# A change to a kernel

A Trainium2 kernel in Tile. Each change is traced through the code before it is run; then its result is given, and at the end why.

## The inputs

From the reference program:

~~~python
D_MODEL = 1024
BATCH = 1
SEQ = 256
DEPTH = 2
GRID_W = 64
CTX_LEN = 256
HEAD_DIM = 64
EPS = 1e-6
ROPE_BASE = 10000.0
ROPE_PAIRS = HEAD_DIM // 4
Q_BLOCK = 128
DA_HEADS = 4
DA_QK = 2 * HEAD_DIM
DA_V = 2 * HEAD_DIM
GLA_HEADS = 4
GLA_DK = 64
GLA_DV = 128
GLA_RANK = 16
GLA_TAU = 16.0
GLA_CHUNK = 64
NA_HEADS = 8
NA_DIM = 64
NA_KR = 8
NA_KC = 16
BR_W = 512
D_FF = 4 * D_MODEL
IN_SPLITS = (DA_HEADS * DA_QK, DA_HEADS * DA_QK, DA_HEADS * DA_V,
             GLA_HEADS * GLA_DK, GLA_HEADS * GLA_DK, GLA_HEADS * GLA_DV, GLA_HEADS * GLA_DV, 2 * GLA_RANK,
             NA_HEADS * NA_DIM, NA_HEADS * NA_DIM, NA_HEADS * NA_DIM,
             D_MODEL, D_MODEL, D_MODEL)
N_IN = sum(IN_SPLITS)
kernel_name = "hybrid_diffattn_gla_natten_prefix_block"
_drawn_inputs = setup_inputs
def setup_inputs(seed: int = 0) -> dict:
    key = jax.random.key(seed)
    ks = jax.random.split(key, 32)
    f32 = jnp.float32
    nrm = lambda k, shape, s: jax.random.normal(k, shape, f32) * s
    d = D_MODEL
    return {
        'x': nrm(ks[0], (BATCH, SEQ, d), 1.0),
        'c': nrm(ks[1], (BATCH, d), 1.0),
        'ctx': nrm(ks[2], (BATCH, CTX_LEN, d), 1.0),
        'c_ctx': nrm(ks[3], (d,), 1.0),
        'w_mod': nrm(ks[4], (DEPTH, d, 6 * d), 0.5 * d ** -0.5),
        'b_mod': nrm(ks[5], (DEPTH, 6 * d), 0.02),
        'norm1_g': 1.0 + nrm(ks[6], (DEPTH, d), 0.02),
        'norm2_g': 1.0 + nrm(ks[7], (DEPTH, d), 0.02),
        'w_in': nrm(ks[8], (DEPTH, d, N_IN), d ** -0.5),
        'da_qn_g': 1.0 + nrm(ks[9], (DEPTH, HEAD_DIM), 0.02),
        'da_kn_g': 1.0 + nrm(ks[10], (DEPTH, HEAD_DIM), 0.02),
        'da_lambda': nrm(ks[11], (DEPTH, 4, HEAD_DIM), 0.1),
        'da_subln_g': 1.0 + nrm(ks[12], (DEPTH, DA_V), 0.02),
        'gla_a2': nrm(ks[13], (DEPTH, 2, GLA_RANK, GLA_HEADS * GLA_DK), GLA_RANK ** -0.5),
        'gla_a_b': nrm(ks[14], (DEPTH, 2, GLA_HEADS * GLA_DK), 0.1),
        'gla_gn_g': 1.0 + nrm(ks[15], (DEPTH, GLA_DV), 0.02),
        'na_qn_g': 1.0 + nrm(ks[16], (DEPTH, NA_DIM), 0.02),
        'na_kn_g': 1.0 + nrm(ks[17], (DEPTH, NA_DIM), 0.02),
        'na_rpb': nrm(ks[18], (DEPTH, NA_HEADS, 2 * NA_KR - 1, 2 * NA_KC - 1), 0.02),
        'w_br_da': nrm(ks[19], (DEPTH, BR_W, d), BR_W ** -0.5),
        'w_br_gla': nrm(ks[20], (DEPTH, BR_W, d), BR_W ** -0.5),
        'w_br_na': nrm(ks[21], (DEPTH, BR_W, d), BR_W ** -0.5),
        'w_out': nrm(ks[22], (DEPTH, d, d), d ** -0.5),
        'w_ff1': nrm(ks[23], (DEPTH, d, D_FF), d ** -0.5),
        'w_ff2': nrm(ks[24], (DEPTH, D_FF, d), D_FF ** -0.5),
    }
def setup_inputs(seed=0):
    import zlib
    import numpy as np
    out = dict(_drawn_inputs(seed))
    spreads = {}
    factors = {'norm1_g': 7.971,
     'norm2_g': 4.484,
     'da_qn_g': 8.0,
     'da_kn_g': 8.0,
     'da_lambda': 4.294,
     'da_subln_g': 64.0,
     'gla_a_b': 7.927,
     'gla_gn_g': 8.0,
     'na_qn_g': 8.0,
     'na_kn_g': 8.0,
     'na_rpb': 64.0}
    for name, (base, spread) in spreads.items():
        noise = np.random.default_rng([zlib.crc32(name.encode()), seed]).standard_normal(out[name].shape)
        drawn = base * np.exp(spread * noise) if base else spread * noise
        out[name] = __import__('jax').numpy.asarray(drawn.astype(out[name].dtype))
    for name, factor in factors.items():
        out[name] = (out[name] * factor).astype(out[name].dtype)
    return out
~~~

## The kernel

This version passes the check below. Parts that the changes do not touch are left out, as marked.

~~~python
import math
from contextlib import ExitStack
import numpy as np
import concourse.bacc as bacc
import concourse.bass as bass
import concourse.tile as tile
from concourse import bass_utils, mybir
from concourse.masks import make_identity
F32 = mybir.dt.float32
F32R = mybir.dt.float32r
I32 = mybir.dt.int32
U8 = mybir.dt.uint8
AF = mybir.ActivationFunctionType
ALU = mybir.AluOpType
AX = mybir.AxisListType
P = 128
D = 1024
KT = D // P
T = 256
NTOK = 512
DEPTH = 2
HD = 64
NH8 = 8
FF = 4 * D
EPS = 1e-6
GRID_W = 64
NA_KC = 16
NA_KR = 8
OFF_DQ, OFF_DK, OFF_DV = 0, 512, 1024
OFF_GQ, OFF_GV, OFF_GG, OFF_GA = 1536, 2048, 2560, 3072
OFF_NQ, OFF_NK, OFF_NV = 3104, 3616, 4128
OFF_GATE = (4640, 5664, 6688)
RS = -1.0 / 8192.0
SA_BMOD, SA_N1, SA_N2, SA_W = 0, 48, 56, 64
SB_GQ, SB_GQP, SB_GK, SB_GKP = 0, 64, 128, 192
SB_LAM, SB_AB, SB_A2 = 256, 512, 1024
SB_SUB, SB_GN, SB_NQ, SB_NK, SB_W = 1536, 1537, 1538, 1539, 1540
NU, NRAW, NW = 58, 2, 3
DMA_US, DMA_LAT = 2.9, 2.2
def build(nc, tc, ctx, a):
    V, S, G, PE, SP = nc.vector, nc.scalar, nc.gpsimd, nc.tensor, nc.sync
    MULT, ADD, SUB = ALU.mult, ALU.add, ALU.subtract
    ALL = [0, 1, 2, 3]
    uid = [0]
    def nm(s):
        uid[0] += 1
        return f"{s}_{uid[0]}"
    ctx.enter_context(tc.manual_schedule())
    cpool = ctx.enter_context(tc.tile_pool(name="cpool", bufs=1))
    pool = ctx.enter_context(tc.tile_pool(name="pool", bufs=1))
    ppool = ctx.enter_context(tc.tile_pool(name="ppool", bufs=1, space=bass.MemoryType.PSUM))
    def const(name, shape, dtype=F32):
        return cpool.tile(shape, dtype, name=name, tag=name)
    def u(name, dtype=F32):
        return pool.tile([P, 512], dtype, name=nm(name), tag="u", bufs=NU)
    def small(name, shape, bufs=2):
        return pool.tile(list(shape), F32, name=nm(name), tag=f"sm_{name}", bufs=bufs)
    PS = {"g": 4, "s": 2, "t": 1, "o": 1}
    def psum(tag):
        return ppool.tile([P, 512], F32, name=nm("ps" + tag), tag=tag, bufs=PS[tag])
    def mm(out, lhsT, rhs, start, stop):
        PE.matmul(out, lhsT, rhs, start=start, stop=stop)
    def rsqrt(dst, x, tmp):
        V.tensor_scalar(dst.bitcast(I32), x.bitcast(I32), -0.5, 1597463007.0, MULT, ADD)
        for thr in (3.0, 12.0, 768.0):
            V.tensor_tensor(tmp, dst, dst, MULT)
            V.tensor_tensor(tmp, tmp, x, MULT)
            V.scalar_tensor_tensor(dst, tmp, -thr, dst, ADD, MULT)
    plan = []
    st = {"dma": 0, "split": 0, "cur": 0, "live": 0, "raw": 0, "clock": 14.0, "dma_end": 12.0}
    raws, parts, arrival = {}, {}, {}
    units = []
    def plan_w(src, width=2048):
        c = len(plan)
        plan.append((src, width))
        for i in range(width // 1024):
            units.append((c, i))
    def plan_mod(src):
        units.append((len(plan), None))
        plan.append((src, 2048))
    def refill(force=False):
        while True:
            if st["dma"] < len(plan) and st["raw"] < NRAW:
                src, w = plan[st["dma"]]
                r = pool.tile([P, w], F32, name=nm("raw"), tag="raw", bufs=NRAW)
                SP.dma_start(r, src)
                raws[st["dma"]] = r
                st["dma_end"] = max(st["dma_end"], st["clock"]) + w / 2048 * DMA_US
                arrival[st["dma"]] = st["dma_end"] + DMA_LAT
                st["dma"] += 1
                st["raw"] += 1
                continue
            if st["split"] == len(units):
                return
            c, i = units[st["split"]]
            if c not in raws or not (force or arrival[c] <= st["clock"]):
                return
            force = False
            if i is not None:
                if st["live"] == NW:
                    return
                st["live"] += 1
                s = raws[c][:, i * 1024:(i + 1) * 1024]
                h = pool.tile([P, 1024], F32R, name=nm("wh"), tag="wh", bufs=NW)
                lo = pool.tile([P, 1024], F32R, name=nm("wl"), tag="wl", bufs=NW)
                S.activation(h, s, AF.Copy)
                V.tensor_tensor(lo, s, h.bitcast(F32), SUB)
                parts[st["split"]] = (h, lo)
                if (i + 1) * 1024 == plan[c][1]:
                    del raws[c]
                    st["raw"] -= 1
            st["split"] += 1
    def take():
        n = st["cur"]
        while st["split"] <= n:
            refill(True)
        st["cur"] += 1
        assert st["split"] > n
        c, i = units[n]
        return raws[c] if i is None else parts.pop(n)
    def retire(mod=False):
        if mod:
            del raws[units[st["cur"] - 1][0]]
            st["raw"] -= 1
        else:
            st["live"] -= 1
    jobs, done, deferred = [], set(), []
    def stream():
        while True:
            if not jobs or (jobs[0][1] is not None and jobs[0][1] not in done):
                yield None
                continue
            key, _, fn = jobs.pop(0)
            for t in fn():
                st["clock"] += t
                refill()
                yield t
                for d in list(deferred):
                    d[0] -= 1
                    if d[0] <= 0:
                        deferred.remove(d)
                        d[1]()
            done.add(key)
    gemm = stream()
    def advance(us):
        while us > 0:
            t = next(gemm)
            if t is None:
                return
            us -= t
    def drain(key):
        while key not in done:
            t = next(gemm)
            assert t is not None or key in done, key
    def weave(gen):
        for us in gen:
            st["clock"] += 0.7
            advance(us)
    def rotate(gens, k, us):
        gens, live = iter(gens), []
        while True:
            while len(live) < k:
                g = next(gens, None)
                if g is None:
                    break
                live.append(g)
                if len(live) < k:
                    break
            if not live:
                return
            for g in list(live):
                if next(g, 0) == 0:
                    live.remove(g)
                yield us
    ident = const("ident", [P, P])
    make_identity(nc, ident)
    ones = const("ones", [P, P])
    V.memset(ones, 1.0)
    rope = const("rope", [P, 2, 2, HD])
    tri = const("tri", [P, 4, P])
    ind = const("ind", [P, P])
    msk = const("msk", [P, 2, 2, P], U8)
    cc = const("cc", [P, KT, 2])
    sc = const("sc", [P, KT, 32])
    sa = [const(f"sa{l}", [P, SA_W]) for l in range(DEPTH)]
    mod = [const(f"mod{l}", [P, 48, 2]) for l in range(DEPTH)]
    scl = [[const(f"scl{l}{n}", [P, KT, 2]) for n in range(2)] for l in range(DEPTH)]
    amask = [const(f"amask{i}", [P, 2, 2, P]) for i in range(2)]
    zb = [[const(f"zb{i}{j}", [P, 512]) for j in range(2)] for i in range(4)]
    def mod_load(l, b):
        ts = []
        for i in range(4):
            t = u("wm")
            SP.dma_start(t, a["w_mod"][l, b][:, i * 512:(i + 1) * 512])
            ts.append(t.rearrange("p (k n) -> p k n", k=2))
        return ts
    def mod_mm(raw):
        ps = psum("t")
        for i in range(2):
            for g in range(4):
                PE.matmul(ps[32 * g:32 * g + 32, :256], sc[:, 2 * g + i, :], raw(2 * g + i), start=i == 0, stop=i == 1,
                          tile_position=(0, 32 * g))
        ev = pool.tile([P, 256], F32, name=nm("mev"), tag="mev", bufs=3)
        S.activation(ev, ps[:, :256], AF.Copy)
        return ev
    def mod_finish(l, b, ev):
        js = [b, KT + b] if b < 8 else [2 * b, 2 * b + 1]
        ps2 = psum("t")
        for i, j in enumerate(js):
            PE.transpose(ps2[:, i * P:(i + 1) * P], ev[:, i * P:(i + 1) * P], ident)
        for i, j in enumerate(js):
            m = mod[l][:, j, :]
            V.tensor_reduce(m, ps2[:, i * P:(i + 1) * P].rearrange("p (g r) -> p r g", g=4)[:, 0:2, :], AX.X, ADD)
            V.tensor_scalar(m, m, sa[l][:, SA_BMOD + j:SA_BMOD + j + 1], None, ADD)
            for n in range(2):
                k = j - (1 if n == 0 else 4) * KT
                if 0 <= k < KT:
                    g = sa[l][:, (SA_N1 if n == 0 else SA_N2) + k:][:, 0:1]
                    V.tensor_scalar(scl[l][n][:, k, :], m, 1.0, g, ADD, MULT)
                    V.tensor_scalar(scl[l][n][:, k, :], scl[l][n][:, k, :], RS, None, MULT)
    def mod_job(l, b, loaded=None):
        if loaded is None:
            plan_mod(a["w_mod"][l, b])
        def run():
            if loaded is None:
                raw = take().rearrange("p (k n) -> p k n", k=KT)
                ev = mod_mm(lambda k: raw[:, k, :])
                retire(mod=True)
            else:
                ev = mod_mm(lambda k: loaded[b][k // 2][:, k % 2, :])
            deferred.append([4, lambda: mod_finish(l, b, ev)])
            yield 1.0
        jobs.append((("mod", l, b), None, run))
    def flush():
        while deferred:
            deferred.pop(0)[1]()
    def norm_stat(acc, k, xk, ncol):
        sq = u("sq") if k else acc
        S.activation(sq[:, :ncol], xk[:, :ncol], AF.Square)
        if k:
            V.tensor_tensor(acc[:, :ncol], acc[:, :ncol], sq[:, :ncol], ADD)
    def norm_rms(acc, ncol):
        nt = ncol // P
        ps = psum("s")
        for t in range(nt):
            mm(ps[:, t * P:(t + 1) * P], acc[:, t * P:(t + 1) * P], ones, True, True)
        ms = small("ms", [P, 4])
        V.tensor_scalar(ms[:, :nt], ps.rearrange("p (t c) -> p t c", c=P)[:, :nt, 0], 1.0 / D, EPS, MULT, ADD)
        r = small("nr", [P, 4])
        tmp = small("nt", [P, 4])
        rsqrt(r[:, :nt], ms[:, :nt], tmp[:, :nt])
        rb = u("rb").rearrange("p (t c) -> p t c", c=P)
        V.tensor_copy(rb[:, :nt], r[:, :nt].unsqueeze(2).to_broadcast([P, nt, P]))
        return rb
    def norm_bcast(rb, ncol):
        pb = psum("o")
        for t in range(ncol // P):
            mm(pb[:, t * P:(t + 1) * P], rb[:, t, :], ident, True, True)
        return pb
    def split_pair(name, ncol):
        if ncol <= 256:
            t = u(name, dtype=F32R)
            return t[:, :ncol], t[:, 256:256 + ncol]
        return u(name, dtype=F32R), u(name, dtype=F32R)
    def split(z):
        h, lo = split_pair("sp", z.shape[-1])
        S.activation(h, z, AF.Copy)
        V.tensor_tensor(lo, z, h.bitcast(F32), SUB)
        return h, lo
    def norm_apply(l, n, k, xk, pb, ncol):
        y = u("hn")
        V.tensor_tensor(y[:, :ncol], xk[:, :ncol], pb[:, :ncol], MULT)
        j = (0 if n == 0 else 3) * KT + k
        for s in range(ncol // T):
            c = slice(s * T, (s + 1) * T)
            S.activation(y[:, c], y[:, c], AF.Identity, bias=mod[l][:, j, s:s + 1], scale=scl[l][n][:, k, s:s + 1])
        return split(y[:, :ncol])
    def norm_jobs(l, n, x, acc, ncol, h, mods, ld):
        rb = []
        def rms():
            rb.append(norm_rms(acc(), ncol))
            yield 0.1
        def apply():
            pb = norm_bcast(rb[0], ncol)
            h.extend(norm_apply(l, n, k, x[k], pb, ncol) for k in range(KT))
            yield 0.1
        half = (len(mods) + 1) // 2
        jobs.append(((l, "rms", n), None, rms))
        for m in mods[:half]:
            mod_job(*m, ld)
        jobs.append(((l, "apply", n), None, apply))
        for m in mods[half:]:
            mod_job(*m, ld)
    def mod_loads(mods):
        ld = {}
        def load():
            for m in mods:
                ld[m[1]] = mod_load(*m)
            yield 0.1
        if mods:
            jobs.append((("load", mods[0]), None, load))
        return ld
    def tok_job(key, src, h, parts_, evac):
        for c in range(2):
            plan_w(src[c])
        def run():
            pss = [psum("g") for _ in parts_]
            for k in range(KT):
                if k % 2 == 0:
                    pc = take()
                wh, wl = [p[:, (k % 2) * 512:(k % 2 + 1) * 512] for p in pc]
                for i, (ps, (t, c0, c1)) in enumerate(zip(pss, parts_)):
                    hh, hl = [x[:, t * P:(t + 1) * P] for x in h[k]]
                    mm(ps[:, c0:c1], hh, wh[:, c0:c1], k == 0, False)
                    mm(ps[:, c0:c1], hh, wl[:, c0:c1], False, False)
                    mm(ps[:, c0:c1], hl, wh[:, c0:c1], False, k == KT - 1)
                    if k == KT - 1:
                        evac(i, ps)
                    if k % 2 == 1 and i == len(parts_) - 1:
                        retire()
                    yield 0.65 * (c1 - c0) / 512
        jobs.append((key, None, run))
    def chan_mm(ps, w, kk, rhs, ncol, first, last):
        wh, wl = [p[:, kk * P:(kk + 1) * P] for p in w]
        rh, rl = [x[:, :ncol] for x in rhs]
        mm(ps[:, :ncol], wh, rh, first, False)
        mm(ps[:, :ncol], wh, rl, False, False)
        mm(ps[:, :ncol], wl, rh, False, last)
        return 0.65 * ncol / 512
    def heads_rms(zs, width):
        n, g = len(zs), 512 // width
        ss = small(f"ss{n * g}", [P, n * g])
        for i, z in enumerate(zs):
            sq = u("hsq")
            S.activation(sq, z, AF.Square)
            V.tensor_reduce(ss[:, i * g:(i + 1) * g], sq.rearrange("p (g w) -> p g w", w=width), AX.X, ADD)
            yield 0.6
        V.tensor_scalar(ss, ss, 1.0 / width, EPS, MULT, ADD)
        r = small(f"sr{n * g}", [P, n * g])
        tmp = small(f"st{n * g}", [P, n * g])
        rsqrt(r, ss, tmp)
        yield 2.0
        return r.rearrange("p (n g) -> p n g", g=g)
    def scale_heads(out, z, r, width):
        g = 512 // width
        V.tensor_tensor(out.rearrange("p (g w) -> p g w", w=width), z.rearrange("p (g w) -> p g w", w=width),
                        r.unsqueeze(2).to_broadcast([P, g, width]), MULT)
    def to_y(src, t0, gain, y):
        for half in range(2):
            ps = psum("t")
            for i in range(2):
                for s in range(2):
                    c = (2 * half + i) * P
                    PE.transpose(ps[:, (2 * i + s) * P:(2 * i + s + 1) * P], src[s][:, c:c + P], ident)
            for i in range(2):
                yh, yl = [x[:, t0 * P:(t0 + 2) * P] for x in y[2 * half + i]]
                p = ps[:, i * 2 * P:(i + 1) * 2 * P]
                S.activation(yh, p, AF.Copy, scale=gain)
                V.scalar_tensor_tensor(yl, p, gain, yh.bitcast(F32), MULT, SUB)
            yield 1.2
    def transpose_probs(e, n):
        ps = psum("t")
        for i in range(n):
            PE.transpose(ps[:, i * P:(i + 1) * P], e[:, i * P:(i + 1) * P], ident)
        pt = u("pt")
        S.activation(pt[:, :n * P], ps[:, :n * P], AF.Copy)
        return pt
    def kq_heads(j, q, k, kgain, out):
        ps = psum("t")
        for t in range(4):
            PE.transpose(ps[:, t * P:(t + 1) * P], k[t][:, j * P:(j + 1) * P], ident)
        kt = u("kT")
        S.activation(kt, ps, AF.Copy, scale=kgain)
        yield 1
        nt = len(q)
        ps = psum("t")
        for t in range(nt):
            PE.transpose(ps[:, t * P:(t + 1) * P], q[t][:, j * P:(j + 1) * P], ident)
        qz = zb[j % 4]
        for i in range(2):
            V.tensor_copy(qz[i][64 * i:64 * i + 64, :nt * P], ps[64 * i:64 * i + 64, :nt * P])
        out[j] = (kt, qz)
    def heads_units(q, k, kgain, unit):
        kq = {}
        nq = len(q)
        order = [kq_heads(0, q, k, kgain, kq)]
        for j in range(4):
            if j < 3:
                order.append(kq_heads(j + 1, q, k, kgain, kq))
            for t in range(nq):
                order.append(unit(j, t, kq))
        return order
    def da_attn(L, lam_init, y):
        l, sb, q, k, v = L["l"], L["sb"], L["dq"], L["dk"], L["dv"]
        nq = len(L["qt"])
        tab = []
        for (g0, g1, f) in ((SB_GQ, SB_GQP, RS * HD ** -0.5), (SB_GK, SB_GKP, RS)):
            t = small("ropet", [P, 2, 2, HD])
            V.tensor_tensor(t[:, 0], rope[:, 0], sb[:, g0:g0 + HD].unsqueeze(1).to_broadcast([P, 2, HD]), MULT)
            V.tensor_tensor(t[:, 1], rope[:, 1], sb[:, g1:g1 + HD].unsqueeze(1).to_broadcast([P, 2, HD]), MULT)
            t2 = t.rearrange("p a t d -> p (a t d)")
            V.tensor_scalar(t2, t2, f, None, MULT)
            gc = small("gainc", [P, HD])
            V.tensor_scalar(gc, sb[:, g0:g0 + HD], f, None, MULT)
            tab.append((t, gc))
        lp = small("lp", [P, 2, HD], 1)
        sl = sb[:, SB_LAM:SB_LAM + 4 * HD].rearrange("p (a b d) -> p a b d", a=2, b=2)
        V.tensor_tensor(lp, sl[:, :, 0], sl[:, :, 1], MULT)
        ls = small("ls", [P, 2], 1)
        V.tensor_reduce(ls, lp, AX.X, ADD)
        S.activation(ls, ls, AF.Exp)
        nlam = small("nlam", [P, 1], 1)
        V.scalar_tensor_tensor(nlam, ls[:, 1:2], -lam_init, ls[:, 0:1], ADD, SUB)
        gain = small("dgain", [P, 1], 1)
        V.tensor_scalar(gain, sb[:, SB_SUB:SB_SUB + 1], 0.5 * (1.0 - lam_init) * RS, None, MULT)
        yield 1.5
        drain((l, "dk"))
        r = yield from heads_rms(q + k, HD)
        h8 = lambda x: x.rearrange("p (h d) -> p h d", d=HD)
        h5 = lambda x: x.rearrange("p (h r f i) -> p h r f i", r=2, f=2, i=16)
        for i, z in enumerate(q + k):
            t = i if i < nq else i - nq
            tb, gc = tab[0 if i < nq else 1]
            scale_heads(z, z, r[:, i], HD)
            if t < 2:
                z2 = u("rope2")
                tb4 = tb.rearrange("p a t (r f i) -> p a t r f i", r=2, f=2)
                for f in range(2):
                    V.tensor_tensor(h5(z2)[:, :, :, f], h5(z)[:, :, :, 1 - f],
                                    tb4[:, 1, t, :, f].unsqueeze(1).to_broadcast([P, NH8, 2, 16]), MULT)
                V.tensor_tensor(h8(z), h8(z), tb[:, 0, t].unsqueeze(1).to_broadcast([P, NH8, HD]), MULT)
                V.tensor_tensor(z, z, z2, ADD)
                yield 2.5
            else:
                V.tensor_tensor(h8(z), h8(z), gc.unsqueeze(1).to_broadcast([P, NH8, HD]), MULT)
                yield 1.2
        o = [u("dao") for _ in range(nq)]
        def unit(h, t, kq):
            kt, qz = kq[h]
            lat = t < 2
            nk = 512 if lat else 256
            k0 = 0 if lat else 256
            st_ = small("dst", [P, 6], 6)
            e = [u("e1"), u("e2")]
            if lat:
                for i in range(2):
                    ps = psum("s")
                    mm(ps, qz[i][:, t * P:(t + 1) * P], kt, True, True)
                    V.tensor_reduce(st_[:, i:i + 1], ps, AX.X, ALU.max, negate=True)
                    S.activation(e[i], ps, AF.Exp, bias=st_[:, i:i + 1], scale=1.0, accum_out=st_[:, 2 + i:3 + i])
                    if i == 0:
                        yield 1
            else:
# ... lines 454 to 480 left out
    def na_attn(L, y):
        l, sb, q, k, v = L["l"], L["sb"], L["nq"], L["nk"], L["nv"]
        nq = len(L["qt"])
        drain((l, "nk"))
        kg = small("nag", [P, 1], 1)
# ... lines 486 to 494 left out
        def bias(j):
            tbs[j] = []
            for i in range(2):
                b = u("tb")[:, :384]
                G.dma_start(b, a["natb"][l, 2 * j + i])
                tbs[j].append(b)
# ... lines 501 to 563 left out
    def gla(L, y):
# ... lines 565 to 581 left out
        drain((l, "gv"))
        hrd = lambda x: x.rearrange("p (h r d) -> p h r d", h=4, r=2)
        bc = lambda x: x.rearrange("p (h d) -> p h d", h=4).unsqueeze(2).to_broadcast([P, 4, 2, HD])
        state = [u("S"), None, None, u("S")]
        G.memset(state[0][0:64, :], 0.0)
# ... lines 587 to 709 left out
    def start(l, h, mods):
        need_ctx = l < DEPTH - 1
        ncol = NTOK if need_ctx else T
        qt = ALL if need_ctx else [0, 1]
        full = lambda ts: [(t, 0, 512) for t in ts]
        wt = lambda g: [a["w_tok"][l, g, c] for c in range(2)]
        L = dict(l=l, h=h, ncol=ncol, qt=qt, need_ctx=need_ctx, m=[None] * KT, mh=[None] * KT)
        def load_sb():
            L["sb"] = pool.tile([P, SB_W], F32, name=nm("sb"), tag="sb", bufs=1)
            G.dma_start(L["sb"], a["sb"][l])
            yield 0.0
        jobs.append(((l, "sb"), None, load_sb))
        def copy_to(lst, cols=None):
            def f(i, ps):
                z = u("z")
                c0, c1 = cols[i][1:] if cols else (0, 512)
                S.activation(z[:, c0:c1], ps[:, c0:c1], AF.Copy)
                lst.append(z)
            return f
        def group(name, g, ts):
            L[name] = []
            tok_job((l, name), wt(g), h, full(ts), copy_to(L[name]))
        def mod_next():
            if mods:
                mod_job(*mods.pop(0))
        p = [(t, 0, 512) if t in qt else (t, 256, 512) for t in ALL]
        L["qk"] = []
        tok_job((l, "qk"), wt(3), h, p, copy_to(L["qk"], p))
        plan_w(a["w_ga"][l], 1024)
        def ga():
            w = take()
            ps = psum("g")
            for k in range(KT):
                yield chan_mm(ps, w, k, h[k], NTOK, k == 0, k == KT - 1)
            retire()
            L["gat"] = u("gat")
            S.activation(L["gat"], ps, AF.Copy)
        jobs.append(((l, "ga"), None, ga))
        L["sg"] = []
        def gate_evac(i, ps):
            t1 = u("sgt")
            S.activation(t1, ps, AF.Tanh, scale=0.5)
            z = u("sg")
            V.scalar_tensor_tensor(z, t1, 1.0, ps, ADD, MULT)
            L["sg"].append(z)
        group("gv", 4, ALL)
        tok_job((l, "gg"), wt(5), h, full(qt), gate_evac)
        for name, g, ts in (("dq", 0, qt), ("dk", 1, ALL), ("dv", 2, ALL)):
            group(name, g, ts)
            mod_next()
        def merge(bi, gi, name):
            m, mh = L["m"], L["mh"]
            def pair(j0):
                plan_w(a["w_gate"][l, gi, j0 // 2])
                plan_w(a["w_br"][l, gi, j0 // 2], 1024)
                def run():
                    y = L[name]
                    pg = []
                    t1 = []
                    for jj in range(2):
                        w = take()
                        ps = psum("g")
                        for k in range(KT):
                            yield chan_mm(ps, w, k, h[k], ncol, k == 0, k == KT - 1)
                        t = u("gt")
                        S.activation(t[:, :ncol], ps[:, :ncol], AF.Tanh, scale=0.5)
                        t1.append(t)
                        retire()
                    w = take()
                    for jj in range(2):
                        j = j0 + jj
                        pb = psum("g")
                        for k in range(4):
                            yield chan_mm(pb, w, jj * 4 + k, y[k], ncol, k == 0, k == 3)
                        t = t1[jj][:, :ncol]
                        if bi == 0:
                            m[j] = u("m")
                            V.scalar_tensor_tensor(m[j][:, :ncol], t, 1.0, pb[:, :ncol], ADD, MULT)
                        else:
                            V.scalar_tensor_tensor(t, t, 1.0, pb[:, :ncol], ADD, MULT)
                            V.tensor_tensor(m[j][:, :ncol], m[j][:, :ncol], t, ADD)
                        if bi == 2:
                            mh[j] = split(m[j][:, :ncol])
                    retire()
                return run
            for j0 in range(0, KT, 2):
                jobs.append(((l, "merge", bi, j0), (l, name), pair(j0)))
                mod_next()
        merge(0, 1, "y_gla")
        for name, g, ts in (("nq", 6, qt), ("nk", 7, ALL), ("nv", 8, ALL)):
            group(name, g, ts)
            mod_next()
        merge(1, 0, "y_da")
        merge(2, 2, "y_na")
        while mods:
            mod_next()
        return L
    def branches(L):
        l, ncol = L["l"], L["ncol"]
        lam_init = 0.8 - 0.6 * math.exp(-0.3 * l)
        new_y = lambda: [split_pair("y", ncol) for _ in range(4)]
        for name, f in (("y_gla", lambda y: gla(L, y)), ("y_da", lambda y: da_attn(L, lam_init, y)),
                        ("y_na", lambda y: na_attn(L, y))):
            L[name] = new_y()
            weave(f(L[name]))
            done.add((l, name))
    def finish(L, x, mods, tr):
        l, ncol, mh = L["l"], L["ncol"], L["mh"]
        last = l == DEPTH - 1
        NQ = 1 if last else 4
        MT = FF // P // NQ
        res, h2 = {}, []
        def mod_next():
            if mods:
                mod_job(*mods.pop(0))
        def residual(ps, k, j):
            for s in range(ncol // T):
                c = slice(s * T, (s + 1) * T)
                V.scalar_tensor_tensor(x[k][:, c], ps[:, c], mod[l][:, j, s:s + 1], x[k][:, c], MULT, ADD)
        for j in range(KT):
            if j % 2 == 0:
                plan_w(a["w_out"][l, j // 2])
            if j == 4:
                ld = mod_loads(tr)
            def out(j=j):
                if j == 0:
                    if l == 0:
                        x.extend(load_x(G))
                    res["acc"] = u("acc")
                w = take()
                ps = psum("g")
                for k in range(KT):
                    yield chan_mm(ps, w, k, mh[k], ncol, k == 0, k == KT - 1)
                retire()
                residual(ps, j, 2 * KT + j)
                norm_stat(res["acc"], j, x[j], ncol)
            jobs.append(((l, "out", j), None, out))
        norm_jobs(l, 1, x, lambda: res["acc"], ncol, h2, tr, ld)
        res["act"] = {}
        for qq in range(NQ):
            for m2 in range(MT // 2):
                gm = qq * MT + 2 * m2
                plan_w(a["w_ff1"][l, gm // 2])
                def ff1(gm=gm):
                    pss = [psum("g") for _ in range(2)]
                    first = gm == 0
                    if first:
                        w = [take(), take()]
                        for k in range(KT):
                            for i in range(2):
                                yield chan_mm(pss[i], w[i], k, h2[k], ncol, k == 0, k == KT - 1)
                    for i in range(2):
                        ps = pss[i]
                        if not first:
                            w = take()
                            for k in range(KT):
                                yield chan_mm(ps, w, k, h2[k], ncol, k == 0, k == KT - 1)
                        r1 = u("r1")
                        S.activation(r1[:, :ncol], ps[:, :ncol], AF.Relu)
                        V.tensor_tensor(r1[:, :ncol], r1[:, :ncol], r1[:, :ncol], MULT)
                        res["act"][gm + i] = split(r1[:, :ncol])
                        retire()
                jobs.append(((l, "ff1", gm), None, ff1))
                mod_next()
            for j0 in range(0, KT, 2):
                nq2 = 4 // NQ
                for q2 in range(nq2):
                    plan_w(a["w_ff2"][l, qq if NQ == 4 else q2, j0 // 2])
                def ff2(qq=qq, j0=j0, nq2=nq2):
                    pss = [psum("g"), psum("g")]
                    for q2 in range(nq2):
                        for i in range(2):
                            w = take()
                            for k in range(8):
                                yield chan_mm(pss[i], w, k, res["act"][(qq + q2) * 8 + k], ncol,
                                              q2 == 0 and k == 0, q2 == nq2 - 1 and k == 7)
                            retire()
                            if q2 < nq2 - 1:
                                continue
                            residual(pss[i], j0 + i, 5 * KT + j0 + i)
                            if qq == NQ - 1:
                                if last:
                                    SP.dma_start(a["out"][j0 + i], x[j0 + i][:, :T])
                                else:
                                    if j0 + i == 0:
                                        res["acc2"] = u("acc")
                                    norm_stat(res["acc2"], j0 + i, x[j0 + i], NTOK)
                jobs.append(((l, "ff2", qq, j0), None, ff2))
                if qq < NQ - 1:
                    mod_next()
        return res
    def load_x(eng):
        x = []
        for k in range(KT):
            t = u("x")
            eng.dma_start(t, a["xc"][k])
            x.append(t)
        return x
    S.dma_start(cc, a["cc"])
    x0 = load_x(S)
    for l in range(DEPTH):
        G.dma_start(sa[l], a["sa"][l])
    h, h1, x = [], [], []
    L0 = start(0, h, [(0, b) for b in range(8, 24)])
    res = finish(L0, x, [(1, b) for b in range(8)] + [(1, b) for b in range(18, 24)], [(1, b) for b in range(8, 13)])
    ld1 = mod_loads([(1, b) for b in range(13, 18)])
    norm_jobs(1, 0, x, lambda: res["acc2"], NTOK, h1, [(1, b) for b in range(13, 18)], ld1)
    L1 = start(1, h1, [])
    finish(L1, x, [], [])
    ld = {b: mod_load(0, b) for b in range(2)}
    refill()
    ld.update({b: mod_load(0, b) for b in range(2, 8)})
    V.memset(sc, 0.0)
    th = const("silu_t", [P, KT, 2])
    S.activation(th, cc, AF.Tanh, scale=0.5)
    V.tensor_scalar(th, th, 0.5, 0.5, MULT, ADD)
    V.tensor_tensor(sc[:, :, 0:2], th, cc, MULT)
    acc = u("acc")
    for k in range(KT):
        norm_stat(acc, k, x0[k], NTOK)
    evs = {}
    def mod_start(b):
        evs[b] = mod_mm(lambda k: ld[b][k // 2][:, k % 2, :])
    rb = norm_rms(acc, NTOK)
    mod_start(0)
    mod_start(1)
    pb = norm_bcast(rb, NTOK)
    mod_finish(0, 0, evs[0])
    next(gemm)
    for k in range(KT):
        if k + 2 < KT:
            mod_start(k + 2)
        if k + 1 < KT:
            mod_finish(0, k + 1, evs[k + 1])
        h.append(norm_apply(0, 0, k, x0[k], pb, NTOK))
        for _ in range(4):
            next(gemm)
    for dst, n in ((tri, "tri"), (ind, "ind"), (rope, "rope")):
        G.dma_start(dst, a[n])
    mskf = u("mskf")
    G.dma_start(mskf, a["msk"])
    V.tensor_copy(msk.rearrange("p h r c -> p (h r c)"), mskf)
    for t in amask:
        G.memset(t, 0.0)
    for pair_ in zb:
        for i in range(2):
            G.memset(pair_[i][64 * (1 - i):64 * (2 - i), :], 0.0)
    branches(L0)
    branches(L1)
    drain((1, "ff2", 0, 6))
def _consts():
    pos = np.arange(T)
    row = (pos // GRID_W).astype(np.float32)
    col = (pos % GRID_W).astype(np.float32)
    fr = (np.float32(10000.0) ** (-np.arange(16, dtype=np.float32) / np.float32(16))).astype(np.float32)
    ar, ac = row[:, None] * fr, col[:, None] * fr
    ca = np.concatenate([np.cos(ar), np.cos(ar), np.cos(ac), np.cos(ac)], 1)
    cb = np.concatenate([-np.sin(ar), np.sin(ar), -np.sin(ac), np.sin(ac)], 1)
    rope = np.stack([ca, cb]).astype(np.float32).reshape(2, 2, P, HD).transpose(2, 0, 1, 3)
    s, t = np.arange(P)[:, None], np.arange(P)[None, :]
    same = (s // 64) == (t // 64)
    tri = np.stack([same & (s <= t), same & (s >= t), same & (s > t), same & (s < t)], 1).astype(np.float32) / 16.0
    ind = np.where(same, np.float32(1.0 / 16), np.float32(0.0))
    m2 = np.stack([same & (s <= t), same & (s >= t)], 1).astype(np.float32)
    msk = np.broadcast_to(m2[:, None], (P, 2, 2, P)).reshape(P, 512).copy()
    return dict(rope=np.ascontiguousarray(rope), tri=np.ascontiguousarray(tri), ind=ind, msk=msk)
def _layout(i):
    c = np.ascontiguousarray
    o = {}
    xT, cT = i["x"][0].T, i["ctx"][0].T
    o["xc"] = c(np.concatenate([xT, cT], 1).reshape(KT, P, NTOK))
    o["cc"] = c(np.stack([i["c"][0], i["c_ctx"]], 1).reshape(KT, P, 2).transpose(1, 0, 2))
    wm = i["w_mod"].reshape(DEPTH, KT, P, 48, P).transpose(0, 3, 2, 1, 4)
    w1 = np.stack([wm[:, 0:8], wm[:, 8:16]], 4)
    w2 = np.stack([wm[:, 16::2], wm[:, 17::2]], 4)
    o["w_mod"] = c(np.concatenate([w1, w2], 1)).reshape(DEPTH, 24, P, KT * 2 * P)
    w_in = i["w_in"]
    def tok(off):
        w = w_in[:, :, off:off + 512].reshape(DEPTH, 2, 4, P, 512)
        return w.transpose(0, 1, 3, 2, 4).reshape(DEPTH, 2, P, 2048)
    o["w_tok"] = c(np.stack([tok(x) for x in (OFF_DQ, OFF_DK, OFF_DV, OFF_GQ, OFF_GV, OFF_GG, OFF_NQ, OFF_NK, OFF_NV)], 1))
    ga = w_in[:, :, OFF_GA:OFF_GA + 32].reshape(DEPTH, KT, P, 32).transpose(0, 2, 1, 3)
    o["w_ga"] = c(np.concatenate([ga] * 4, 3)).reshape(DEPTH, P, KT * P)
    g = np.stack([w_in[:, :, x:x + D] for x in OFF_GATE], 1).reshape(DEPTH, 3, KT, P, 4, 2, P)
    o["w_gate"] = c(g.transpose(0, 1, 4, 3, 5, 2, 6)).reshape(DEPTH, 3, 4, P, 2048)
    br = np.stack([i["w_br_da"], i["w_br_gla"], i["w_br_na"]], 1).reshape(DEPTH, 3, 4, P, 4, 2, P)
    o["w_br"] = c(br.transpose(0, 1, 4, 3, 5, 2, 6)).reshape(DEPTH, 3, 4, P, 1024)
    wo = i["w_out"].reshape(DEPTH, KT, P, 4, 2, P)
    o["w_out"] = c(wo.transpose(0, 3, 2, 4, 1, 5)).reshape(DEPTH, 4, P, 2048)
    f1 = i["w_ff1"].reshape(DEPTH, KT, P, 16, 2, P)
    o["w_ff1"] = c(f1.transpose(0, 3, 2, 4, 1, 5)).reshape(DEPTH, 16, P, 2048)
    f2 = i["w_ff2"].reshape(DEPTH, 4, 8, P, 4, 2, P)
    o["w_ff2"] = c(f2.transpose(0, 1, 4, 3, 5, 2, 6)).reshape(DEPTH, 4, 4, P, 2048)
    sa = np.zeros((DEPTH, P, SA_W), np.float32)
    sa[:, :, SA_BMOD:SA_BMOD + 48] = i["b_mod"].reshape(DEPTH, 48, P).transpose(0, 2, 1)
    sa[:, :, SA_N1:SA_N1 + KT] = i["norm1_g"].reshape(DEPTH, KT, P).transpose(0, 2, 1)
    sa[:, :, SA_N2:SA_N2 + KT] = i["norm2_g"].reshape(DEPTH, KT, P).transpose(0, 2, 1)
    o["sa"] = sa
    sb = np.zeros((DEPTH, P, SB_W), np.float32)
    perm = np.arange(HD).reshape(2, 2, 16)[:, ::-1].reshape(HD)
    sb[:, :, SB_GQ:SB_GQ + HD] = i["da_qn_g"][:, None, :]
    sb[:, :, SB_GQP:SB_GQP + HD] = i["da_qn_g"][:, None, perm]
    sb[:, :, SB_GK:SB_GK + HD] = i["da_kn_g"][:, None, :]
    sb[:, :, SB_GKP:SB_GKP + HD] = i["da_kn_g"][:, None, perm]
    sb[:, :, SB_LAM:SB_LAM + 256] = i["da_lambda"].reshape(DEPTH, 1, 256)
    ab = i["gla_a_b"].reshape(DEPTH, 2, 4, HD).transpose(0, 2, 1, 3)
    sb[:, :, SB_AB:SB_AB + 512] = ab.reshape(DEPTH, 1, 512)
    a2 = np.zeros((DEPTH, 2, 16, 4, 2, HD), np.float32)
    src = i["gla_a2"].reshape(DEPTH, 2, 16, 4, HD)
    for r in range(2):
        a2[:, r, :, :, r, :] = src[:, r]
    sb[:, 0:32, SB_A2:SB_A2 + 512] = a2.reshape(DEPTH, 32, 512)
    sb[:, :, SB_SUB] = i["da_subln_g"]
    sb[:, :, SB_GN] = i["gla_gn_g"]
    sb[:, :, SB_NQ] = np.concatenate([i["na_qn_g"]] * 2, 1)
    sb[:, :, SB_NK] = np.concatenate([i["na_kn_g"]] * 2, 1)
    o["sb"] = sb
    p = np.arange(P)
    r2, cq = p // GRID_W, p % GRID_W
    dd, mk = np.arange(6), np.arange(GRID_W)
    rr = dd[None, :] - 2 - r2[:, None] + NA_KR - 1
    c0 = np.clip(cq - NA_KC // 2, 0, GRID_W - NA_KC)
    inw = (mk[None, :] >= c0[:, None]) & (mk[None, :] < c0[:, None] + NA_KC)
    rc = np.clip(mk[None, :] - cq[:, None] + NA_KC - 1, 0, 2 * NA_KC - 2)
    tb = i["na_rpb"][:, :, rr[:, :, None], rc[:, None, :]]
    tb = np.where(inw[None, None, :, None, :], tb, np.float32(-1e30))
    o["natb"] = c(tb.reshape(DEPTH, NH8, P, 384).astype(np.float32, copy=False))
    return o
def kernel(**inputs):
    arrs = _layout({k: np.asarray(v) for k, v in inputs.items()})
    arrs.update(_consts())
    nc = bacc.Bacc("TRN2", target_bir_lowering=False, num_devices=1)
    a = {}
    for n, v in arrs.items():
        a[n] = nc.dram_tensor(n, v.shape, mybir.dt.from_np(v.dtype), kind="ExternalInput").ap()
    a["out"] = nc.dram_tensor("out", (KT, P, T), F32, kind="ExternalOutput").ap()
    with tile.TileContext(nc) as tc, ExitStack() as ctx:
        build(nc, tc, ctx, a)
    nc.finalize()
    r = bass_utils.run_bass_kernel_spmd(nc, [arrs], core_ids=[0])
    out = r.results[0]["out"]
    return np.ascontiguousarray(out.reshape(D, T).T)[None]
~~~

## The check

Each version is built for the chip and then run in the instruction-level simulator with its race detector on. The run must end, and the outputs must be finite and agree with the reference within bounds. A version can fail by a data race, a semaphore race, a deadlock, NaN or inf, wrong values, a read of memory that it has not written, or a refusal by the build. The simulator fills memory that was never written with NaN and refuses most reads of bytes that still belong to an earlier tile. Tile gives a tile its slot at its first write; tiles of one tag take their slots in the order in which the code first writes them, while other ready work may be reordered; a deadlock over slots is found when the kernel is built.

## Change 1, to the kernel above

~~~diff
--- before.py
+++ after.py
@@ -222,6 +222,8 @@
         if loaded is None:
             plan_mod(a["w_mod"][l, b])
         def run():
+            while len(deferred) > 1:
+                deferred.pop(0)[1]()
             if loaded is None:
                 raw = take().rearrange("p (k n) -> p k n", k=KT)
                 ev = mod_mm(lambda k: raw[:, k, :])
@@ -284,13 +286,10 @@
             pb = norm_bcast(rb[0], ncol)
             h.extend(norm_apply(l, n, k, x[k], pb, ncol) for k in range(KT))
             yield 0.1
-        half = (len(mods) + 1) // 2
         jobs.append(((l, "rms", n), None, rms))
-        for m in mods[:half]:
+        for m in mods:
             mod_job(*m, ld)
         jobs.append(((l, "apply", n), None, apply))
-        for m in mods[half:]:
-            mod_job(*m, ld)
     def mod_loads(mods):
         ld = {}
         def load():
@@ -911,11 +910,11 @@
         G.dma_start(sa[l], a["sa"][l])
     h, h1, x = [], [], []
     L0 = start(0, h, [(0, b) for b in range(8, 24)])
-    res = finish(L0, x, [(1, b) for b in range(8)] + [(1, b) for b in range(18, 24)], [(1, b) for b in range(8, 13)])
-    ld1 = mod_loads([(1, b) for b in range(13, 18)])
-    norm_jobs(1, 0, x, lambda: res["acc2"], NTOK, h1, [(1, b) for b in range(13, 18)], ld1)
+    res = finish(L0, x, [(1, b) for b in range(14)], [(1, b) for b in range(14, 17)])
+    t1 = [(1, b) for b in range(17, 20)]
+    norm_jobs(1, 0, x, lambda: res["acc2"], NTOK, h1, t1, mod_loads(t1))
     L1 = start(1, h1, [])
-    finish(L1, x, [], [])
+    finish(L1, x, [], [(1, b) for b in range(20, 24)])
     ld = {b: mod_load(0, b) for b in range(2)}
     refill()
     ld.update({b: mod_load(0, b) for b in range(2, 8)})
@@ -935,15 +934,19 @@
     mod_start(1)
     pb = norm_bcast(rb, NTOK)
     mod_finish(0, 0, evs[0])
+    mod_start(2)
+    mod_finish(0, 1, evs[1])
+    h.append(norm_apply(0, 0, 0, x0[0], pb, NTOK))
     next(gemm)
     for k in range(KT):
-        if k + 2 < KT:
-            mod_start(k + 2)
         if k + 1 < KT:
-            mod_finish(0, k + 1, evs[k + 1])
-        h.append(norm_apply(0, 0, k, x0[k], pb, NTOK))
+            h.append(norm_apply(0, 0, k + 1, x0[k + 1], pb, NTOK))
         for _ in range(4):
             next(gemm)
+        if k + 3 < KT:
+            mod_start(k + 3)
+        if k + 2 < KT:
+            mod_finish(0, k + 2, evs[k + 2])
     for dst, n in ((tri, "tri"), (ind, "ind"), (rope, "rope")):
         G.dma_start(dst, a[n])
     mskf = u("mskf")
~~~

### Trace

1. Hunks, in order.
   - `mod_job.run`: a loop that empties `deferred` down to one entry before the job's matmuls. It touches tag "mev" (3 buffers) and PSUM tag "t" (1 bank).
   - `norm_jobs`: all mods now sit between "rms" and "apply".
   - Driver: layer 1's 24 mod blocks are regrouped as 0–13 streamed, 14–16, 17–19 and 20–23 preloaded, the last in layer 1's `finish`. Tag "u" (58 slots) and the SP queue are touched.
   - Prologue: `mod_start`, `mod_finish` and `norm_apply` are reordered against the qk job's steps.

2. The `deferred` loop. Could an entry run twice, or the list change under an iteration? The stream does `for t in fn()`, then `yield t`, then `for d in list(deferred)`. `run` executes only when the `for t in fn()` advances, which is outside the countdown loop. A popped entry is gone from the list, and the countdown iterates over a fresh copy, so `deferred.remove(d)` always finds its element.

3. Count "mev" for four mods in a row (20–23). `deferred.append([4, ...])` is followed by one yield and one decrement.
   - Job 20 starts with, at most, one leftover, and the list then has at most two entries.
   - Job 21 pops to one before `mod_mm`, then two; jobs 22 and 23 likewise.
   - Live `ev` tiles never exceed two, against 3 buffers.

   Without the loop, four entries would be pending at once, with counts 1, 2, 3, 4 before the last decrement, so a fourth `ev` would need a fourth buffer. The loop is what makes four consecutive mods possible.

4. PSUM "t" has one bank. A popped `mod_finish` writes `ps2` by two transposes and reads it by `V.tensor_reduce`; then `mod_mm` writes `ps` and `S.activation(ev, ps[:, :256], AF.Copy)` reads it. Each bank use is fully emitted, readers included, before the next tile of the tag, and by the count in step 3 the `ev` that the activation writes finds a free "mev" buffer, so no cycle arises. In `mod_mm` each g writes its own 32-partition strip with `start=i == 0`; the Trainium skill's PSUM page states that clearing covers the bank times the written quadrants, so the four strips do not clear one another's bits.

5. Does layer 1 get every modulation column before its first read? `js = [b, KT + b] if b < 8 else [2 * b, 2 * b + 1]`.
   - Blocks 0–7 give columns 0–15, read by `norm_apply(1, 0, ...)`.
   - Blocks 8–11 give 16–23, read by `residual(ps, j, 2 * KT + j)`.
   - Blocks 12–19 give 24–39, read by the second norm.
   - Blocks 20–23 give 40–47, read by `5 * KT + j0 + i`.

   The list covers 0–23 without gap or overlap.

6. Timing of the streamed ones. Layer 0's `finish` has NQ = 4 and MT = 8: `mod_next` is called four times after ff1 and four after ff2 per quarter, except none after ff2 in the last. Quarter 0 takes blocks 0–7, quarter 1 takes 8–13. The old list also had 14 entries, so none is left over. Many yields follow before layer 1's apply, so the deferred finishes have been emitted.

7. Preloaded 14–16 finish early in layer 0's ff1 jobs. Blocks 17–19 run before layer 1's first apply; up to two may still be deferred there, but apply reads only columns 0–15. They finish within the following qk yields, long before the second norm.

8. Blocks 20–23 are between layer 1's second "rms" and "apply". At apply two finishes may be pending; apply reads columns 24–39 only. Apply yields once, and the first ff1 job yields once per `chan_mm`, 32 times. All are emitted before ff2's `residual` reads column 40. Emission order is write before read, so the dependency goes the right way.

9. Does the moved apply in layer 0 still have its own modulation? It needs layer 0 columns 24–39. `start` consumes blocks 8–23 through 3 + 4 + 3 + 4 + 4 = 18 `mod_next` chances for 16 blocks, all ahead of the out jobs.

10. Unit order against `take()`. `plan_mod` runs only when `loaded is None`, in the same call that appends the job. Streamed blocks keep their positions; preloaded ones add no unit. `mod_loads(t1)` is evaluated as an argument before `norm_jobs` appends, so its load job precedes "rms", and `loaded[b]` has keys 17–19 when read. In `finish`, `ld` is bound at j == 4, before `norm_jobs`.

11. "u" slots. Layer 0's groups fall from five blocks (20 tiles) to three (12 tiles), which lowers pressure. Layer 1 is new: 16 "wm" tiles before out job 4. `ncol` is 256, so `split_pair` puts both halves in one tile: x 8, mh 8, acc 1, wm 16, plus transients, about 35. h1's 16 tiles had their last read in the third merge's gates, and out jobs come after that merge, which itself waits on `done` for "y_na"; attention tiles are finished by then. Later, x 8, h2 8 and act 32 make 48 plus a few, with "wm" already dead since all four mods precede apply. The limit of 58 holds.

12. SP queue: could the 16 loads block a weight load that frees their slots? Slots come from work emitted earlier, whose weight DMAs were emitted earlier on SP too, because `take()` forces them before use. No loop of waits forms.

13. Prologue by hand. Start 0, 1; finish 0; start 2; finish 1; apply 0, which reads columns 0 and 8 written by finish 0. One `next(gemm)` runs the sb job.
    - k=0: apply 1 (finish 1 done); four nexts run qk's k=0 over four parts, reading `h[0]`; start 3; finish 2.
    - k=4: apply 5; qk reads `h[4]`; start 7; finish 6.
    - k=5: apply 6; no start; finish 7.
    - k=6: apply 7, whose finish was emitted at k=5.
    - k=7: qk reads `h[7]`; nothing else.

    Every `evs` key exists before use, and `h` reaches length 8.

14. Prologue buffers: at most two `ev` tiles are pending. Before the loop, x0 8 + wm 32 + acc, sq, rb is about 43 slots; each `mod_start` retires four while each apply adds two lasting tiles. `pb` in tag "o" lives until apply 7, and qk uses only "g". That closes within limits.

15. Mods also run while layer 0's gla generator is woven. Parts of gla are left out, so whether it holds "t" across a yield cannot be read; the streamed mod positions there are the same.

16. Weighing. Riskiest is the four consecutive mods in layer 1, closed by `while len(deferred) > 1`; next is the 16-tile load, closed by the slot count in step 11. No fault was found, so the forecast is that the check is passed, with remaining doubt in the unseen attention lines.

Verdict before the run: it passes the check (chance of passing: 90 in 100).

### Result

The version passed the check.

## Why change 1 passed

A near version deadlocked:

~~~text
DeadlockException: Deadlock detected!
Tile raw_2370_12268 (needed by I-12269, InstDMACopy from kernel.py::86) is waiting for a slot of tag 'raw' of pool 'pool' (bufs=2); all of that tag's slots are held by raw_2313_11956, raw_2322_12024.
Tile pst_2339_12118 (needed by I-12119, InstMatmult from kernel.py::210) is waiting for a slot of tag 't' of pool 'ppool' (bufs=1); all of that tag's slots are held by pst_2337_12107.
Tile mev_2338_12116 (needed by I-12117, InstActivation from kernel.py::204) is waiting for a slot of tag 'mev' of pool 'pool' (bufs=3); all of that tag's slots are held by mev_2332_12083, mev_2334_12094, mev_2336_12105.
[cut]
~~~

From that version to this one:

~~~diff
--- before.py
+++ after.py
@@ -223,4 +223,6 @@
             plan_mod(a["w_mod"][l, b])
         def run():
+            while len(deferred) > 1:
+                deferred.pop(0)[1]()
             if loaded is None:
                 raw = take().rearrange("p (k n) -> p k n", k=KT)
~~~

The riskiest place is layer 1's group of four preloaded mod jobs, blocks 20–23, which run back to back between "rms" and "apply". Each takes a "mev" tile (`bufs=3`), and a finish comes only after four yields (`deferred.append([4, ...])`). `while len(deferred) > 1: deferred.pop(0)[1]()` emits the older finishes before the next `mod_mm`, so at most two `ev` tiles are live.

The near version differs only by lacking that loop. Its fourth job reaches `mod_mm` with three finishes pending. The message fits: mev_2332, mev_2334 and mev_2336 hold all three slots and mev_2338 waits. The only "t" bank is held by pst_2337, likely the fourth job's product, which the activation into mev_2338 must read. pst_2339, likely the first job's finish, needs that bank before its transposes can free mev_2332. That is a cycle; the "raw" wait is likely downstream.

Only the four-block group exceeds three buffers; the groups 14–16 and 17–19 fit without the loop. That the message belongs to blocks 20–23 follows from this count, since the message names no block. The buffer counts are in the code's tags, and the held slots and the waits are in the message; that a slot is reused only after its tile's last reader is Tile's rule for releasing a tile.

On a chip. No chip run of this version is shown, and a pass in the simulator leaves that open.

The trace in hindsight. The forecast was right. Step 3 decided it: it counted four pending finishes against three "mev" buffers without the loop, and two with it; the near version's message confirms the first count, and the pass agrees with the second.

Step 8 is false in one number: "once per `chan_mm`, 32 times". The first ff1 job runs 8 values of k for 2 weights, 16 yields. Two pending finishes with counts of at most 4 are still emitted well before ff2.

Step 7 is loose on when the finishes come: block 14's is popped at the start of block 16's job, before apply, and block 18's follows the sb job's yield. Both are earlier than it says, so its conclusion stands.

Step 15 rests on left-out lines of gla, as it says. The pass settles that doubt and the slot totals of steps 11 and 14 for the build. The remaining counts stand: 18 mod chances for 16 blocks, 14 streamed blocks, 33 lasting tiles before transients.

To carry over. When deferred work holds a tile per job and jobs are regrouped back to back, count the tiles pending at the last job's allocation against that tag's `bufs`. Check whether the finish that frees one also needs a bank the new job is holding.
